# A change to a kernel

A Trainium2 kernel in raw Bass. Each change is traced through the code before it is run; then its result is given, and at the end why.

## The inputs

From the reference program:

~~~python
D_MODEL = 1024
BATCH = 1
SEQ = 2048
DEPTH = 1
HEAD_DIM = 64
ATTN_WIDTH = D_MODEL // 2
N_HEADS = ATTN_WIDTH // HEAD_DIM
N_KV_HEADS = 2
KV_GROUP = N_HEADS // N_KV_HEADS
KV_WIDTH = N_KV_HEADS * HEAD_DIM
WINDOW = 128
ATTN_BLOCK = 128
ROPE_THETA = 10000.0
NEG_INF = -1e30
LRU_WIDTH = D_MODEL - ATTN_WIDTH
LRU_BLOCKS = 8
LRU_BLOCK_DIM = LRU_WIDTH // LRU_BLOCKS
CONV_WIDTH = 4
LRU_C = 8.0
MIX_WIDTH = ATTN_WIDTH + LRU_WIDTH
IN_WIDTH = ATTN_WIDTH + 2 * KV_WIDTH + 2 * LRU_WIDTH
N_EXPERTS = 64
TOP_K = 8
N_GROUPS = 8
TOPK_GROUPS = 4
D_EXPERT = D_MODEL // 4
ROUTED_SCALE = 2.5
MOE_BLOCK = 128
ALPHA = (2.0 * DEPTH) ** 0.25
BETA = (8.0 * DEPTH) ** -0.25
NORM_EPS = 1e-5
kernel_name = "hymba_swa_rglru_moe_deepnorm"
_drawn_inputs = setup_inputs
def setup_inputs(seed: int = 0) -> dict:
    key = jax.random.key(seed)
    ks = jax.random.split(key, 32)
    L = DEPTH
    f32 = jnp.float32
    def nrm(k, shape, scale):
        return jax.random.normal(k, shape, f32) * scale
    u = jax.random.uniform(ks[8], (L, LRU_WIDTH), f32, minval=0.9, maxval=0.999)
    s = u ** (1.0 / LRU_C)
    lam = jnp.log(s) - jnp.log1p(-s)
    return {
        "x": nrm(ks[0], (BATCH, SEQ, D_MODEL), 1.0),
        "w_in": nrm(ks[1], (L, D_MODEL, IN_WIDTH), D_MODEL ** -0.5),
        "conv_w": nrm(ks[2], (L, CONV_WIDTH, LRU_WIDTH), CONV_WIDTH ** -0.5),
        "conv_b": nrm(ks[3], (L, LRU_WIDTH), 0.02),
        "w_rg": nrm(ks[4], (L, LRU_BLOCKS, LRU_BLOCK_DIM, LRU_BLOCK_DIM), LRU_BLOCK_DIM ** -0.5),
        "b_rg": nrm(ks[5], (L, LRU_WIDTH), 0.02),
        "w_ig": nrm(ks[6], (L, LRU_BLOCKS, LRU_BLOCK_DIM, LRU_BLOCK_DIM), LRU_BLOCK_DIM ** -0.5),
        "b_ig": nrm(ks[7], (L, LRU_WIDTH), 0.02),
        "lam": lam,
        "sinks": nrm(ks[9], (L, N_HEADS), 0.5),
        "g_attn": 1.0 + nrm(ks[10], (L, ATTN_WIDTH), 0.02),
        "g_lru": 1.0 + nrm(ks[11], (L, LRU_WIDTH), 0.02),
        "w_out": nrm(ks[12], (L, MIX_WIDTH, D_MODEL), MIX_WIDTH ** -0.5 * BETA),
        "ln1_g": 1.0 + nrm(ks[13], (L, D_MODEL), 0.02),
        "ln1_b": nrm(ks[14], (L, D_MODEL), 0.02),
        "w_router": nrm(ks[15], (L, D_MODEL, N_EXPERTS), D_MODEL ** -0.5),
        "e_bias": nrm(ks[16], (L, N_EXPERTS), 0.01),
        "w_gate": nrm(ks[17], (L, N_EXPERTS, D_MODEL, D_EXPERT), D_MODEL ** -0.5),
        "w_up": nrm(ks[18], (L, N_EXPERTS, D_MODEL, D_EXPERT), D_MODEL ** -0.5),
        "w_down": nrm(ks[19], (L, N_EXPERTS, D_EXPERT, D_MODEL), D_EXPERT ** -0.5 * BETA),
        "ws_gate": nrm(ks[20], (L, D_MODEL, D_EXPERT), D_MODEL ** -0.5),
        "ws_up": nrm(ks[21], (L, D_MODEL, D_EXPERT), D_MODEL ** -0.5),
        "ws_down": nrm(ks[22], (L, D_EXPERT, D_MODEL), D_EXPERT ** -0.5 * BETA),
        "ln2_g": 1.0 + nrm(ks[23], (L, D_MODEL), 0.02),
        "ln2_b": nrm(ks[24], (L, D_MODEL), 0.02),
    }
def setup_inputs(seed=0):
    import zlib
    import numpy as np
    out = dict(_drawn_inputs(seed))
    spreads = {}
    factors = {'b_rg': 4.924, 'b_ig': 4.215, 'sinks': 4.88, 'ln2_g': 2.912, 'ln2_b': 2.849}
    for name, (base, spread) in spreads.items():
        noise = np.random.default_rng([zlib.crc32(name.encode()), seed]).standard_normal(out[name].shape)
        drawn = base * np.exp(spread * noise) if base else spread * noise
        out[name] = __import__('jax').numpy.asarray(drawn.astype(out[name].dtype))
    for name, factor in factors.items():
        out[name] = (out[name] * factor).astype(out[name].dtype)
    return out
~~~

## The kernel

This version passes the check below. Parts that the changes do not touch are left out, as marked.

~~~python
from contextlib import ExitStack
import numpy as np
import concourse.bass as bass
from concourse import mybir
P = 128
D = 1024
SEQ = 2048
TILES = SEQ // P
KC = D // P
HD = 64
HEADS = 8
KVH = 2
ATT = 512
LRU = 512
LC = LRU // P
TAPS = 4
IN_W = 1792
Q_COL, KV_COL, XR_COL, YG_COL = 0, 512, 768, 1280
GROUP = 4
GT = GROUP * P
GROUPS = TILES // GROUP
EXPERTS = 64
TOP_K = 8
EGROUPS = 8
EG_SIZE = EXPERTS // EGROUPS
TOPK_GROUPS = 4
FE = 256
ROUTED_SCALE = 2.5
BLOCKS = SEQ * TOP_K // P + EXPERTS
ROW_W = D + EXPERTS
ROWS = SEQ + P
# ... lines 32 to 35 left out
W_SLOTS = 2
AHEAD = 4
EARLY = 8
HT_AHEAD = 6
# ... lines 40 to 42 left out
WORDS = BLOCKS + AHEAD
NEXT_BIT, RANK_BIT, FIRST_BIT = 6, 12, 19
F = mybir.dt.float32
FR = mybir.dt.float32r
# ... lines 47 to 78 left out
def mixer(nc, x, w_in, conv_w, conv_b, w_rg, b_rg, w_ig, b_ig, lam, sinks, g_attn, g_lru,
# ... lines 80 to 82 left out
    spent = []
    with ExitStack() as ctx:
        def sb(name, shape, dt=F):
            return ctx.enter_context(nc.sbuf_tensor(name, shape, dt))
        def sem(name):
            spent.append(nc.alloc_semaphore(name=name))
            return spent[-1]
# ... lines 90 to 192 left out
        x_in = [sem(f"x_in{i}") for i in range(GROUP)]
# ... lines 194 to 360 left out
        def _(act):
            with nc.allow_non_contiguous_dma("small constants"):
                act.dma_start(lamc, lam[0].rearrange("(c p) -> p c", p=P)).then_inc(ident_lam_in, 16)
                act.dma_start(rows[0:TAPS * LC, :], conv_w[0].rearrange("k (c p) -> (k c) p", p=P)).then_inc(rows_in, 16)
                for i, v in ((0, conv_b), (1, b_rg), (2, b_ig), (4, g_lru)):
                    at = (TAPS + i) * LC
                    act.dma_start(rows[at:at + LC, :], v[0].rearrange("(c p) -> c p", p=P)).then_inc(rows_in, 16)
                at = (TAPS + 3) * LC
# ... lines 369 to 555 left out
        def _(dve):
            def low_x(t, g):
                u = T["x", t, g]
                dve.wait_ge(xhi_s, GROUP * g + t + 1)
                at = slice(t * P, (t + 1) * P)
# ... lines 561 to 794 left out
        def _(pe):
# ... lines 796 to 917 left out
            def halves(b, g):
# ... lines 919 to 969 left out
    def wait(self, eng, sem, behind=0, per=1, of=None):
# ... lines 971 to 1006 left out
def output_and_route(nc, passed, x, w_out, ln1_g, ln1_b, w_router, e_bias, ident, before_h, mixed, ssa, ssl,
                     htab, hT_d, mask, cum, raw_gu, raw_d, wo_hi, wo_lo, early, prefetch, row_out, hT_out, wt_out, acc, kept_out, spent, ahead, load_consts):
    wohi_s, wolo_s, mixed_in = early[1:]
    s_hi, s_lo, psG, psA, shared_in, hi_s, lo_s, first_in, gu_s = ahead
    HALF = KC // 2
    used_up = []
    routes = [(t, 2) for t in range(0, TILES, 2)]
    with ExitStack() as ctx:
        def sb(name, shape, dt=F):
            return ctx.enter_context(nc.sbuf_tensor(name, shape, dt))
        def ps(name, shape):
            return ctx.enter_context(nc.psum_tensor(name, shape, F))
        def sem(name):
            used_up.append(nc.alloc_semaphore(name=name))
            return used_up[-1]
        wo = wo_view(raw_gu)
        wr = sb("wrouter", [P, KC, EXPERTS])
        before = sb("before", [P, EGROUPS, EGROUPS])
# ... lines 1025 to 1036 left out
        hT = [sb(f"hT{i}", [P, KC, P]) for i in range(2)]
# ... lines 1038 to 1161 left out
        def _(act):
            def high(n):
                act.wait_ge(mixed_in[n % 2], 16 * (n // 2 + 1))
                if n >= 2:
                    act.wait_ge(projL_s, n - 1)
                nc.scalar.activation(mT_hi[n % 2][:], mT[n % 2][:], ACT.Copy).then_inc(mhi_s, 1)
# ... lines 1168 to 1213 left out
        def _(dve):
            done = [0]
            def link(ins):
                done[0] += 1
                ins.then_inc(chain_s, 1)
                dve.wait_ge(chain_s, done[0])
# ... lines 1220 to 1269 left out
            def group_order(r):
                w = routes[r][1]
                gj = bcast(gs[:, 0:w, :], 2, EGROUPS)
                gi = bcast(gs[:, 0:w, :], 3, EGROUPS)
# ... lines 1274 to 1348 left out
        def _(pe):
# ... lines 1350 to 1367 left out
            def first_tile():
                pe.wait_ge(mhi_s, 1)
                for part, (left, right) in enumerate(passes):
                    for k in range(KC):
                        acc, k0 = (psA, 0) if k < HALF else (psL, HALF)
# ... lines 1373 to 1397 left out
            def shared_gate_up(n, parts):
                for part in parts:
                    left, right = ((mT_hi, s_hi), (mT_lo, s_hi), (mT_hi, s_lo))[part]
# ... lines 1401 to 1407 left out
                    for k in range(KC):
                        m = nc.tensor.matmul(psG[n], left[n][:, k, :], right[:, k, :],
                                             start=(part == 0 and k == 0), stop=(part == 2 - n and k == KC - 1))
                if parts[-1] == 2 - n:
                    m.then_inc(gu_s, 1)
# ... lines 1413 to 1419 left out
            shared_gate_up(0, (0, 1))
            turn(TILES - 1)
            shared_gate_up(0, (2,))
            route(TILES - 1)
# ... lines 1424 to 1432 stand in the diff
    with ExitStack() as ctx:
        def sb(name, shape, dt=F):
            return ctx.enter_context(nc.sbuf_tensor(name, shape, dt))
        def ps(name, shape):
            return ctx.enter_context(nc.psum_tensor(name, shape, F))
        def sem(name):
            return ctx.enter_context(nc.semaphore(name))
        BF = mybir.dt.bfloat16
        tri = sb("tri", [P, P], BF)
        ones = sb("ones3", [P, P], BF)
        maskb = sb("maskb", [P, TILES, EXPERTS], BF)
        cumb = sb("cumb", [P, TILES + 1, EXPERTS], BF)
# ... lines 1445 to 1451 stand in the diff
        nbi = sb("nbi", [P, EXPERTS], I32)
        nbj = sb("nbj", [P, EXPERTS], I32)
        nb = sb("nb", [P, EXPERTS])
        one = sb("one", [P, EXPERTS])
# ... lines 1456 to 1462 left out
        rank = sb("rank", [P, EXPERTS])
        bs = sb("bs", [P, EXPERTS])
        last_block = sb("last_block", [P, 2])
        bclamp = sb("bclamp", [P, 2])
# ... lines 1467 to 1481 stand in the diff
        psD = psRank[:, 0:8, :].rearrange("p t e -> p (t e)")
        psC = psO[:, 1, :]
        psH = ps("psH", [P, 512])
        psY = ps("psY", [P, 2, 512])
# ... lines 1486 to 1511 left out
        hotp_s = sem("hotp_s")
        hot_s = sem("hot_s")
        disp_s = sem("disp_s")
        idx_s = sem("idx_s")
# ... lines 1516 to 1521 stand in the diff
            return range(sum(DISPATCHED[:n]), sum(DISPATCHED[:n + 1]))
        @block.sync
        def _(sp):
            def load_hT(n):
                sp.wait_ge(hT_out[n % 2], 16 * (n // 2 + 1))
                if n >= DONE + 2:
                    sp.wait_ge(hTlo_s, n - DONE - 1)
                sp.dma_start(hT[n % 2][:], hT_d[n]).then_inc(hT_in[n % 2], 16)
            def load_h(n):
                sp.wait_ge(row_out[n % 2], 16 * (n // 2 + 1))
                if n >= 2:
                    sp.wait_ge(out_s, n - 1)
                sp.dma_start(h[n % 2][:], htab[n * P:(n + 1) * P, 0:D]).then_inc(h_in[n % 2], 16)
            def store(n):
                sp.wait_ge(out_s, n + 1)
                sp.dma_start(acc[n * P:(n + 1) * P, :], out[n % 2][:]).then_inc(acc_out[n % 2], 16)
# ... lines 1538 to 1542 left out
            sp.dma_start(htab[SEQ:ROWS, 0:D], zeros[:]).then_inc(pads_out, 16)
            sp.dma_start(htab[SEQ:ROWS, D:ROW_W], zeros[:, 0:EXPERTS]).then_inc(pads_out, 16)
            sp.dma_start(acc[SEQ:ROWS, :], zeros[:]).then_inc(pads_out, 16)
            load_hT(4)
            load_hT(5)
            prefetch_first(sp)
            for n in range(EARLY):
# ... lines 1550 to 1554 left out
                if n == EARLY - 3:
                    sp.wait_ge(gu_s, EARLY)
                    prefetch_second(sp)
            for k in range(2):
                sp.wait_ge(kept_out[k], 16 * (TILES - EARLY) // 2)
                sp.wait_ge(wt_out[k], 16 * TILES // 4)
            sp.wait_ge(pads_out, 48)
        @block.gpsimd
        def _(pool):
# ... lines 1564 to 1569 stand in the diff
            for k in range(2):
                pool.wait_ge(wt_out[k], 16 * TILES // 4)
            pool.wait_ge(idx_s, 2)
            for k in range(2):
                nc.gpsimd.tensor_copy(gi[k][:], idx[:, k:k + 1]).then_inc(gi_s, 1)
                pool.wait_ge(gi_s, k + 1)
                nc.gpsimd.indirect_dma_start(out=xg[k][:], out_offset=None, in_=htab,
                                             in_offset=bass.IndirectOffsetOnAxis(ap=gi[k][:, 0:1], axis=0)).then_inc(x_in[k], 16)
        @block.scalar
        def _(act):
            nc.scalar.activation(cumb[:], cum[:], ACT.Copy).then_inc(cast_s, 1)
            def high(n):
                act.wait_ge(hT_in[n % 2], 16 * ((n - DONE) // 2 + 1))
                if n >= DONE + 2:
                    act.wait_ge(gu_s, n - 1)
                nc.scalar.activation(hT_hi[n % 2][:], hT[n % 2][:], ACT.Copy).then_inc(hThi_s, 1)
            def silu(n):
                act.wait_ge(gu_s, n + 1)
                if n:
                    act.wait_ge(H_s, n)
                nc.scalar.activation(sg[:], psG[n % 2][:, 0:FE], ACT.Silu).then_inc(silu_s, 1)
            def high_HT(n):
# ... lines 1592 to 1594 left out
                nc.scalar.activation(HT_hi[:], psH[:, 0:FE].rearrange("p (a b) -> p a b", a=2), ACT.Copy).then_inc(HThi_s, 1)
            def places(n):
                if compared(n):
                    act.wait_ge(away_s, n // 3 + 1)
                else:
# ... lines 1600 to 1604 left out
                    for k in range(TOP_K):
                        last = nc.scalar.activation(away[n % 2][:, k, :], iota[:, 0:P], ACT.Abs, scale=-1.0, bias=dpf[:, n, k:k + 1])
                    last.then_inc(abs_s, 1)
                    act.wait_ge(abs_s, n - n // 3 + 1)
                if n >= RING:
                    act.wait_ge(disp_s, n - RING + 1)
                if compared(n):
                    nc.scalar.activation(OP[n % RING][:], away[n % 2][:], ACT.Relu, scale=token[:, n:n + 1]).then_inc(hotp_s, 1)
# ... lines 1613 to 1620 stand in the diff
                if n + 1 < EARLY:
                    silu(n + 1)
                high_HT(n)
# ... lines 1624 to 1629 stand in the diff
                if n == EARLY - 3:
                    for t in dispatched(n + 1):
                        places(t)
        @block.vector
        def _(dve):
            done = [0]
            def link(ins):
                done[0] += 1
                ins.then_inc(seq, 1)
                dve.wait_ge(seq, done[0])
            def low(n):
                dve.wait_ge(hThi_s, n - DONE + 1)
                nc.vector.tensor_tensor(hT_lo[n % 2][:], hT[n % 2][:], hT_hi[n % 2][:], ALU.subtract).then_inc(hTlo_s, 1)
            def product(n):
# ... lines 1644 to 1646 left out
                nc.vector.tensor_tensor(H[n % 2][:], sg[:], psG[n % 2][:, FE:2 * FE], ALU.mult).then_inc(H_s, 1)
            def low_HT(n):
                dve.wait_ge(HThi_s, n + 1)
                nc.vector.tensor_tensor(HT_lo[:], psH[:, 0:FE].rearrange("p (a b) -> p a b", a=2), HT_hi[:],
                                        ALU.subtract).then_inc(HTlo_s, 1)
            def finish(n):
                dve.wait_ge(y_s, n + 1)
                dve.wait_ge(h_in[n % 2], 16 * (n // 2 + 1))
                if n >= 2:
                    dve.wait_ge(acc_out[n % 2], 16 * (n // 2))
                elif n == 0:
                    dve.wait_ge(pads_out, 48)
                nc.vector.scalar_tensor_tensor(out=out[n % 2][:], in0=h[n % 2][:], scalar=ALPHA,
                                               in1=psY[:].rearrange("p a b -> p (a b)"),
                                               op0=ALU.mult, op1=ALU.add).then_inc(out_s, 1)
            def expert_starts():
                dve.wait_ge(count_s, 1)
# ... lines 1664 to 1669 stand in the diff
            def positions():
                dve.wait_ge(count_s, 3)
                nc.vector.tensor_tensor(dm, psRank[:], bcast(bst[:], 1, TILES), ALU.add).then_inc(dm_s, 1)
                dve.wait_ge(dm_s, 1)
                link(nc.vector.tensor_tensor(dm, dm, mask[:], ALU.mult))
# ... lines 1675 to 1683 left out
            def blocks(n):
                if compared(n):
                    dve.wait_ge(hotp_s, n - 1)
                    nc.vector.tensor_tensor(away[n % 2][:], bcast(iota[:, 0:P], 1, TOP_K), bcast(dpf[:, n, :], 2, P),
                                            ALU.is_equal).then_inc(away_s, 1)
                if n >= RING:
                    dve.wait_ge(disp_s, n - RING + 1)
                nc.vector.tensor_tensor(OB[n % RING][:], bcast(iota[:], 1, TOP_K), bcast(dbf[:, n, :], 2, BLOCKS),
                                        ALU.is_equal).then_inc(hot_s, 1)
            def indices():
                dve.wait_ge(disp_s, TILES + 1)
                link(nc.vector.tensor_scalar(none[:], psD[:, 0:BLOCKS], 0.0, blockno[:, 0:1], ALU.is_equal, ALU.mult))
                link(nc.vector.tensor_scalar(some[:], psD[:, 0:BLOCKS], -1.0, float(SEQ), ALU.mult, ALU.add))
                nc.vector.tensor_tensor(idx[:, 0:BLOCKS], none[:], some[:], ALU.add).then_inc(idx_s, 1)
# ... lines 1698 to 1715 left out
            def codes():
# ... lines 1717 to 1719 left out
                at = be[:, 0, :]
# ... lines 1721 to 1732 left out
            def split_low(pieces, first):
                for n, (raw, hi, lo) in enumerate(pieces):
                    dve.wait_ge(shared_hi_s, first + n + 1)
                    nc.vector.tensor_tensor(lo, raw, hi, ALU.subtract).then_inc(shared_lo_s, 1)
# ... lines 1737 to 1744 left out
            for k in range(2):
                dve.wait_ge(row_out[k], 16 * TILES // 2)
                dve.wait_ge(hT_out[k], 16 * TILES // 2)
                dve.wait_ge(kept_out[k], 16 * (TILES - EARLY) // 2)
# ... lines 1749 to 1756 left out
            for n in range(EARLY):
# ... lines 1758 to 1761 left out
                    if n + 3 < EARLY:
                        low(n + 3)
                if n < EARLY - 2:
                    for t in dispatched(n):
# ... lines 1766 to 1771 stand in the diff
                        blocks(t)
                if n == 1:
                    ranks_of_used()
                elif n in (2, 3):
# ... lines 1776 to 1781 left out
        def _(pe):
            pe.wait_ge(cast_s, 3)
            nc.tensor.matmul(psC[:, 0:EXPERTS], ones[:], cumb[:, TILES, :], start=True, stop=True).then_inc(count_s, 1)
            def row_ranks():
                pe.wait_ge(tri_s, 1)
                for hf in range(2):
                    t8 = slice(hf * 8, hf * 8 + 8)
# ... lines 1789 to 1791 left out
            def gate_up(n, parts):
                for part in parts:
                    left, right = ((hT_hi, s_hi), (hT_lo, s_hi), (hT_hi, s_lo))[part]
# ... lines 1795 to 1802 left out
                if parts[-1] == 2:
                    m.then_inc(gu_s, 1)
# ... lines 1805 to 1811 left out
            def dispatch(n):
# ... lines 1813 to 1821 left out
                m.then_inc(disp_s, 1)
            def down(n):
# ... lines 1824 to 1829 left out
                for hf in range(2):
                    for part, (left, right) in enumerate(((HT_hi, 0), (HT_hi, 1), (HT_lo, 0))):
                        if part == 2 and hf == 0:
                            pe.wait_ge(HTlo_s, n + 1)
                        for c in range(2):
                            m = nc.tensor.matmul(psY[:, hf, :], left[:, c, :], s_d[:, right, c, hf * 512:(hf + 1) * 512],
                                                 start=(part == 0 and c == 0), stop=(part == 2 and c == 1))
                m.then_inc(y_s, 1)
            def table_row():
                pe.wait_ge(be_s, 1)
                for j in range(2):
                    nc.tensor.matmul(psC[0:1, j * P:(j + 1) * P], code[:, j:j + 1], ident[:], start=True, stop=True).then_inc(row_s, 1)
# ... lines 1842 to 1845 left out
            for n in range(1, EARLY):
# ... lines 1847 to 1853 left out
                if n == EARLY - 2:
                    nc.tensor.matmul(psD[:, 0:BLOCKS], zr[:, 0:P], zr[:], start=False, stop=True, skip_group_check=True).then_inc(disp_s, 1)
                    table_row()
                if n + 2 >= EARLY:
                    down(n)
# ... lines 1859 to 1865 stand in the diff
            return ctx.enter_context(nc.sbuf_tensor(name, shape, dt))
        def ps(name, shape):
            return ctx.enter_context(nc.psum_tensor(name, shape, F))
# ... lines 1869 to 1876 stand in the diff
        xT_hi = [sb(f"xT_hi{i}", [P, KC, P], FR) for i in range(2)]
        xT_lo = [sb(f"xT_lo{i}", [P, KC, P], FR) for i in range(2)]
        sg = sb("sg5", [P, FE])
        H = [sb(f"H5_{i}", [P, FE]) for i in range(2)]
        HT_hi = sb("HT_hi", [P, FE // P, P], FR)
        HT_lo = sb("HT_lo", [P, FE // P, P], FR)
        psG = [ps(f"psG5_{i}", [P, 2 * FE]) for i in range(2)]
        psX = [ps(f"psX5_{i}", [P, HALF, P]) for i in range(2)]
        psH = ps("psH5", [P, 512])
        psY = ps("psY5", [P, 2, 512])
        gate_in, up_in, down_in = loaded
        si_s = sem("si_s")
        turned = [sem(f"turned{i}") for i in range(2)]
# ... lines 1890 to 1898 stand in the diff
        H_s = sem("H5_s")
        HTps_s = sem("HTps5_s")
        HThi_s = sem("HThi_s")
        HTlo_s = sem("HTlo_s")
# ... lines 1903 to 1905 left out
        def load(eng, ap, high):
            _, v = nc.values_load_multi_w_load_instructions(
                ap, engines=[eng.engine], min_val=0, max_val=high,
                skip_runtime_bounds_check_because="the tables hold block counts and expert numbers clamped on the chip")
            return v
        def within(v, low, high):
            return nc.s_assert_within(v, low, high, skip_runtime_bounds_check_because="the table's fields have these ranges")
        class Entry:
            def __init__(self, word):
                self.word = word
            def expert(self):
                return within(self.word & (EXPERTS - 1), 0, EXPERTS - 1)
            def next(self):
                return within((self.word >> NEXT_BIT) & (EXPERTS - 1), 0, EXPERTS - 1)
# ... lines 1920 to 1926 stand in the diff
            ap = table[0:1, first:first + n] if isinstance(first, int) else table[0:1, bass.ds(first, n)]
            return [Entry(v) for v in load(eng, ap, (1 << FIRST_BIT + 1) - 1)]
        GU_SPLITS = 2
        def parts(raw, slot):
            def piece(t, at, k):
                return t[:, bass.ds(at, 1) if not isinstance(at, int) else slice(at, at + 1), k, :].rearrange("p a k n -> p (a k) n")
            for t, hi, lo, k in ((wgu, gu_hi, gu_lo, slice(0, HALF)), (wgu, gu_hi, gu_lo, slice(HALF, KC)),
                                 (wd, d_hi, d_lo, slice(0, FE // P))):
                yield piece(t, raw, k), piece(hi, slot, k), piece(lo, slot, k)
        def when_first(eng, entry, body):
            with eng.If(entry.first() > 0):
                body()
            with eng.Else():
                eng.sem_inc(passed, 1)
# ... lines 1941 to 1944 left out
        def turns(eng, body):
            nt = eng.value_load(n_turns[0:1, 0:1], min_val=0, max_val=BLOCKS // TURN)
            with eng.Fori(0, BLOCKS // TURN // BUNCH) as j:
                with eng.If(j * BUNCH < nt):
                    with eng.Fori(0, BUNCH) as q:
# ... lines 1950 to 1952 left out
                        with eng.Else():
                            eng.sem_inc(passed, 1)
                with eng.Else():
                    eng.sem_inc(passed, 1)
            return nt
        @block.sync
        def _(sp):
            with sp.Fori(0, EXPERTS // W_SLOTS - 1) as i:
                for s in range(W_SLOTS):
                    e = i * W_SLOTS + W_SLOTS + s
                    before = sp.value_load(table[0:1, bass.ds(e + WORDS, 1)], min_val=0, max_val=EXPERTS)
                    for w, sm, dst in ((w_gate, gate_in, wgu[:, s, :, 0:FE]), (w_up, up_in, wgu[:, s, :, FE:]),
# ... lines 1965 to 1967 left out
                        else:
                            sp.wait_ge(gulo_s, 2 * before)
                        carry_wait(sp, passed)
                        sp.wait_ge(sm, e * 16)
                        carry_wait(sp, passed)
                        sp.dma_start(dst, w[0, bass.ds(e, 1)].rearrange("a (k p) n -> p (a k) n", p=P)).then_inc(sm, 16)
            for s, prefetch in enumerate((prefetch_shared, prefetch_hT)):
                before = sp.value_load(table[0:1, WORDS + EXPERTS + s:WORDS + EXPERTS + s + 1], min_val=0, max_val=EXPERTS)
                sp.wait_ge(dlo_s, before)
                carry_wait(sp, passed)
                sp.wait_ge(gulo_s, 2 * before)
                carry_wait(sp, passed)
                prefetch(sp)
            for sm in (gate_in, up_in, down_in):
                sp.wait_ge(sm, 16 * EXPERTS)
        @block.gpsimd
        def _(pool):
            def gather(b, slot, nth):
                nc.gpsimd.tensor_copy(gi[slot][:], idx[:, bass.ds(b, 1)] if not isinstance(b, int) else idx[:, b:b + 1]).then_inc(gi_s, 1)
                pool.wait_ge(gi_s, nth)
                carry_wait(pool, passed)
                nc.gpsimd.indirect_dma_start(out=xg[slot][:], out_offset=None, in_=htab,
                                             in_offset=bass.IndirectOffsetOnAxis(ap=gi[slot][:, 0:1], axis=0)).then_inc(x_in[slot], 16)
# ... lines 1991 to 1994 left out
            for k in range(2):
                pool.wait_ge(acc_out[k], 16 * EARLY // 2)
            def body(i):
                for n, s, k in steps(i):
                    pool.wait_ge(turned[1], s.n + 3)
                    pool.wait_ge(pairw_s, s.n + 3)
                    carry_wait(pool, passed)
                    gather(s.n + AHEAD, k, s.n + AHEAD + 1)
                    nc.gpsimd.tensor_copy(si[k][:], idx[:, bass.ds(s.n, 1)]).then_inc(si_s, 1)
# ... lines 2004 to 2006 left out
                    pool.wait_ge(added[1 - k], (s.turn + k) * 16)
                    carry_wait(pool, passed)
                    nc.gpsimd.indirect_dma_start(out=acc, out_offset=bass.IndirectOffsetOnAxis(ap=si[k][:, 0:1], axis=0),
                                                 in_=y[k][:], in_offset=None, compute_op=ALU.add).then_inc(added[k], 16)
            nt = turns(pool, body)
            for k in range(2):
                pool.wait_ge(x_in[k], nt * (16 * TURN // 2) + 16 * AHEAD // 2)
            carry_wait(pool, passed)
        @block.scalar
        def _(act):
            def evac_x(nth, slot):
                for h in range(2):
                    act.wait_ge(turned[h], nth)
                    nc.scalar.activation(xT_hi[slot][:, h * HALF:(h + 1) * HALF, :], psX[h][:], ACT.Copy).then_inc(xhi_s[h], 1)
            def high(src, dst, done):
# ... lines 2022 to 2034 stand in the diff
                act.wait_ge(up_in, e * 16 + 16)
                if before is not None:
                    act.wait_ge(gu_s, before)
                for src, hi, lo in list(parts(within(e & 1, 0, 1), 1 - entry.slot()))[0:2]:
                    high(src, hi, guhi_s)
            def split_down(entry, before):
                e = entry.next()
                act.wait_ge(down_in, e * 16 + 16)
                if before is not None:
                    act.wait_ge(yps_s[1], before)
                for src, hi, lo in list(parts(within(e & 1, 0, 1), 1 - entry.slot()))[2:]:
                    high(src, hi, dhi_s)
            def silu(nth, slot, products):
                act.wait_ge(gu_s, nth)
                if products is not None:
                    act.wait_ge(H_s, products)
                nc.scalar.activation(sg[:], psG[slot][:, 0:FE], ACT.Silu).then_inc(silu_s, 1)
            high(*pieces[2][0:2], dhi_s)
            when_first(act, block0, lambda: split_gate_up(block0, None))
            silu(1, 0, None)
            evac_x(2, 1)
            when_first(act, block0, lambda: split_down(block0, None))
            when_first(act, block1, lambda: split_gate_up(block1, 1))
            def body(i):
                nexts = entries(act, i * TURN + 1, TURN + 1)
                for n, s, k in steps(i):
                    s.wait(act, HTps_s)
                    nc.scalar.activation(HT_hi[:], psH[:, 0:FE].rearrange("p (a b) -> p a b", a=2), ACT.Copy).then_inc(HThi_s, 1)
# ... lines 2063 to 2066 left out
                    act.wait_ge(added[k], s.turn * 16)
                    nc.scalar.activation(y[k][:, 0:512], psY[:, 0, :], ACT.Copy).then_inc(y_s[0], 1)
# ... lines 2069 to 2071 left out
        def _(dve):
            def evac_x(h, nth, slot):
                dve.wait_ge(xhi_s[h], nth)
                at = slice(h * HALF, (h + 1) * HALF)
                nc.vector.tensor_tensor(xT_lo[slot][:, at, :], psX[h][:], xT_hi[slot][:, at, :], ALU.subtract).then_inc(xlo_s[h], 1)
# ... lines 2077 to 2088 stand in the diff
                if n == 2:
                    dve.wait_ge(dhi_s, entry.rank() + 1)
                else:
                    dve.wait_ge(guhi_s, entry.rank() * GU_SPLITS + n + 1)
                carry_wait(dve, passed)
                low(n, src, hi, lo)
            def pair_weight(entry, slot, gathered):
                dve.wait_ge(x_in[slot], gathered * 16)
                carry_wait(dve, passed)
                nc.vector.tensor_copy(pairw[slot][:], xg[slot][:, bass.ds(entry.expert() + D, 1)]).then_inc(pairw_s, 1)
            def product(nth, slot):
# ... lines 2100 to 2103 left out
                nc.vector.scalar_tensor_tensor(out=H[slot][:], in0=psG[slot][:, FE:2 * FE], scalar=pairw[slot][:],
                                               in1=sg[:], op0=ALU.mult, op1=ALU.mult).then_inc(H_s, 1)
            split_first(1)
            for h in range(2):
                evac_x(h, 1, 0)
            split_first(2)
            pair_weight(block0, 0, 1)
# ... lines 2111 to 2119 left out
            def body(i):
                nexts = entries(dve, i * TURN + 1, TURN + 1)
                for n, s, k in steps(i):
                    s.wait(dve, HThi_s)
                    nc.vector.tensor_tensor(HT_lo[:], psH[:, 0:FE].rearrange("p (a b) -> p a b", a=2), HT_hi[:],
                                            ALU.subtract).then_inc(HTlo_s, 1)
# ... lines 2126 to 2132 left out
                    dve.wait_ge(added[k], s.turn * 16)
# ... lines 2134 to 2138 left out
        def _(pe):
# ... lines 2140 to 2170 left out
            block0, block1 = entries(pe, 0, 2)
            pe.wait_ge(x_in[0], 16)
# ... lines 2173 to 2176 left out
            pe.wait_ge(x_in[1], 16)
# ... lines 2178 to 2182 left out
            pe.wait_ge(x_in[0], 32)
# ... lines 2184 to 2186 left out
            def body(i):
                words = entries(pe, i * TURN, TURN + 2)
                for n, s, k in steps(i):
# ... lines 2190 to 2194 left out
                    carry_wait(pe, passed)
                    s.wait(pe, HThi_s)
                    carry_wait(pe, passed)
                    for h in range(2):
                        for part, (left, right) in enumerate(((HT_hi, d_hi), (HT_hi, d_lo), (HT_lo, d_hi))):
                            if h == 0 and part == 2:
                                s.wait(pe, HTlo_s)
                                carry_wait(pe, passed)
                            for c in range(2):
                                m = nc.tensor.matmul(psY[:, h, :], left[:, c, :],
                                                     right[:, bass.ds(w, 1), c, h * 512:(h + 1) * 512].rearrange("p a n -> p (a n)"),
# ... lines 2206 to 2210 left out
                    carry_wait(pe, passed)
                    turn_H(1 - k)
                    pe.wait_ge(x_in[1 - k], (s.turn + k + 2) * 16 )
                    carry_wait(pe, passed)
                    for h in range(2):
# ... lines 2216 to 2222 stand in the diff
    return raw_d[:, 1, i - 4, :].rearrange("p (k n) -> p k n", k=KC)
def share_and_norm(nc, passed, ident, ln2_g, ln2_b, hT_d, acc, out, raw_gu, raw_d, shared_in, hT_in, n_turns, added):
    LATE = TILES - EARLY
    with ExitStack() as ctx:
        def sb(name, shape, dt=F):
            return ctx.enter_context(nc.sbuf_tensor(name, shape, dt))
        def ps(name, shape):
            return ctx.enter_context(nc.psum_tensor(name, shape, F))
        def sem(name):
            return ctx.enter_context(nc.semaphore(name))
        s_gu = sb("s_gu6", [P, 2, KC, 2 * FE], FR)
        s_d = sb("s_d6", [P, 2, FE // P, D], FR)
        hT = [late_view(raw_gu, raw_d, i) for i in range(HT_AHEAD)]
        hT_hi = [sb(f"hT6_hi{i}", [P, KC, P], FR) for i in range(2)]
        hT_lo = [sb(f"hT6_lo{i}", [P, KC, P], FR) for i in range(2)]
        sg = sb("sg6", [P, FE])
        H = [sb(f"H6_{i}", [P, FE]) for i in range(2)]
        HT_hi = sb("HT6_hi", [P, FE // P, P], FR)
        HT_lo = sb("HT6_lo", [P, FE // P, P], FR)
        gain = sb("gain6", [P, D])
        bias = sb("bias6", [P, D])
        nhalf = sb("nhalf6", [P, 1])
        z = sb("z6", [P, TILES, D])
# ... lines 2246 to 2254 left out
        psG = [ps(f"psG6_{i}", [P, 2 * FE]) for i in range(2)]
# ... lines 2256 to 2268 left out
        gu_s = sem("gu6_s")
# ... lines 2270 to 2334 left out
        def _(pool):
# ... lines 2336 to 2338 left out
            def link(ins):
                done[0] += 1
                ins.then_inc(small_s, 1)
                pool.wait_ge(small_s, done[0])
            def at(t):
# ... lines 2344 to 2380 left out
        def _(act):
# ... lines 2382 to 2384 left out
            def high(n):
                j = n - EARLY
                act.wait_ge(hT_in[j % HT_AHEAD], 16 * (j // HT_AHEAD + 1))
                if j >= 2:
                    act.wait_ge(gu_s, j - 1)
                nc.scalar.activation(hT_hi[n % 2][:], hT[j % HT_AHEAD], ACT.Copy).then_inc(hThi_s, 1)
# ... lines 2391 to 2524 left out
        def _(pe):
            def gate_up(n, parts):
                j = n - EARLY
                for part in parts:
                    left, right = ((hT_hi, 0), (hT_lo, 0), (hT_hi, 1))[part]
# ... lines 2530 to 2578 left out
def decoder_layer(nc, x, w_in, conv_w, conv_b, w_rg, b_rg, w_ig, b_ig, lam, sinks, g_attn, g_lru, w_out,
                  ln1_g, ln1_b, w_router, e_bias, w_gate, w_up, w_down, ws_gate, ws_up, ws_down, ln2_g, ln2_b,
                  ident_h, cos_h, sin_h, mask_h, maskf_h, before_h, tri_h, token_h, blockno_h, iota_h, out):
    mixed = nc.dram_tensor("mixed", [TILES, P, KC, P], F).ap()
    split_d = nc.dram_tensor("split_d", [2 * LC, P, 2, KC, P], F).ap()
    htab = nc.dram_tensor("htab", [ROWS, ROW_W], F).ap()
    hT_d = nc.dram_tensor("hT_d", [TILES, P, KC, P], F).ap()
    acc = nc.dram_tensor("acc", [ROWS, D], F).ap()
    with ExitStack() as ctx:
        def sb(name, shape, dt=F):
            return ctx.enter_context(nc.sbuf_tensor(name, shape, dt))
        ident = sb("ident", [P, P])
        ssa = sb("ssa", [P, TILES])
        ssl = sb("ssl", [P, TILES])
        idx = sb("idx", [P, WORDS], I32)
        table = sb("table", [1, WORDS + W_SLOTS + EXPERTS], I32)
        n_turns = sb("n_turns", [1, 1], I32)
        passed = ctx.enter_context(nc.semaphore("passed"))
        with ExitStack() as under:
            def sbu(name, shape, dt, side):
                return under.enter_context(nc.sbuf_tensor(name, shape, dt, side=side))
# ... lines 2600 to 2608 left out
        raw_gu = sb("raw_gu", [P, W_SLOTS, KC, 2 * FE])
        raw_d = sb("raw_d", [P, W_SLOTS, FE // P, D])
        early = ([ctx.enter_context(nc.semaphore(f"wo_in{i}")) for i in range(KC // 2)],
                 ctx.enter_context(nc.semaphore("wohi_s")), ctx.enter_context(nc.semaphore("wolo_s")),
                 [ctx.enter_context(nc.semaphore(f"mixed_in{i}")) for i in range(2)])
        out_weights = ExitStack()
        wo_hi, wo_lo = (out_weights.enter_context(nc.sbuf_tensor(n, [P, KC, D], FR, side="right")) for n in ("wo_hi", "wo_lo"))
        spent = mixer(nc, x, w_in, conv_w, conv_b, w_rg, b_rg, w_ig, b_ig, lam, sinks, g_attn, g_lru,
              ident, ident_h, cos_h, sin_h, mask_h, maskf_h, split_d, mixed, ssa, ssl,
              w_out, raw_gu, raw_d, wo_hi, wo_lo, shared, early)
        loaded = [ctx.enter_context(nc.semaphore(n)) for n in ("gate_in", "up_in", "down_in")]
        shared_in = ctx.enter_context(nc.semaphore("shared_in"))
        hT_in = [ctx.enter_context(nc.semaphore(f"hT6_in{i}")) for i in range(HT_AHEAD)]
        kept_out = [ctx.enter_context(nc.semaphore(f"kept_out{i}")) for i in range(2)]
        added = [ctx.enter_context(nc.semaphore(f"added{i}")) for i in range(2)]
        row_out = [ctx.enter_context(nc.semaphore(f"row_out{i}")) for i in range(2)]
        hT_out = [ctx.enter_context(nc.semaphore(f"hT_out{i}")) for i in range(2)]
        wt_out = [ctx.enter_context(nc.semaphore(f"wt_out{i}")) for i in range(2)]
        shared_hi_s = ctx.enter_context(nc.semaphore("ahead_hi_s"))
        shared_lo_s = ctx.enter_context(nc.semaphore("ahead_lo_s"))
        first_in = [ctx.enter_context(nc.semaphore(f"first_in{i}")) for i in range(2)]
        shared_gu_s = ctx.enter_context(nc.semaphore("shared_gu_s"))
# ... lines 2631 to 2634 left out
        def prefetch_hT(eng):
            for i in range(HT_AHEAD):
                eng.dma_start(late_view(raw_gu, raw_d, i), hT_d[EARLY + i]).then_inc(hT_in[i], 16)
        def prefetch_first(eng):
            load_expert(eng, w_gate, w_up, w_down, 0, 0, raw_gu, raw_d, loaded)
        def prefetch_second(eng):
            for sm in loaded:
                eng.wait_ge(sm, 16)
            load_expert(eng, w_gate, w_up, w_down, 1, 1, raw_gu, raw_d, loaded)
        place_in = ctx.enter_context(nc.semaphore("place_in"))
        gathered = ExitStack()
        with ExitStack() as routing:
            def sbr(name, shape):
                return routing.enter_context(nc.sbuf_tensor(name, shape, F))
            mask = sbr("mask", [P, TILES, EXPERTS])
            cum = sbr("cum", [P, TILES + 1, EXPERTS])
            dpf = sbr("dpf", [P, TILES, TOP_K])
            dbf = sbr("dbf", [P, TILES, TOP_K])
            consts = (sbr("trif", [P, P]), sbr("iota", [P, BLOCKS]), sbr("token", [P, 2 * TILES]), sbr("blockno", [P, 2]))
            s_hi = routing.enter_context(nc.sbuf_tensor("s_hi", [P, KC, 2 * FE], FR))
            psG0 = routing.enter_context(nc.psum_tensor("psG0", [P, 2 * FE], F))
            psO = routing.enter_context(nc.psum_tensor("psO", [P, 2, 512], F))
            ahead = (s_hi, raw_gu_lo[:, 1], [psG0[:], psO[:, 0, :]], psO, shared_in, shared_hi_s, shared_lo_s, first_in, shared_gu_s)
# ... lines 2658 to 2664 left out
            spent = output_and_route(nc, passed, x, w_out, ln1_g, ln1_b, w_router, e_bias, ident, before_h, mixed,
                             ssa[:], ssl[:], htab, hT_d, mask, cum, raw_gu, raw_d, wo_hi, wo_lo, early, prefetch_shared,
                             row_out, hT_out, wt_out, acc, kept_out, spent, ahead, load_consts)
            out_weights.close()
            xg = [gathered.enter_context(nc.sbuf_tensor(f"xg{i}", [P, ROW_W], F, side="right")) for i in range(2)]
# ... lines 2670 to 2681 stand in the diff
        share_and_norm(nc, passed, ident, ln2_g, ln2_b, hT_d, acc, out, raw_gu, raw_d, shared_in, hT_in, n_turns, added)
def shape_constants():
    f = np.float32
    inv = (10000.0 ** (-np.arange(0, HD, 2) / HD)).astype(f)
    ang = np.arange(SEQ, dtype=f)[:, None] * inv[None, :]
# ... lines 2687 to 2702 left out
_INS = ["x", "w_in", "conv_w", "conv_b", "w_rg", "b_rg", "w_ig", "b_ig", "lam", "sinks", "g_attn", "g_lru", "w_out",
        "ln1_g", "ln1_b", "w_router", "e_bias", "w_gate", "w_up", "w_down", "ws_gate", "ws_up", "ws_down",
        "ln2_g", "ln2_b"]
_OUTS = [((1, SEQ, D), "float32")]
def kernel(**inputs):
# ... lines 2708 to 2714 left out
    for name in _INS + list(consts):
        a = _np.ascontiguousarray(inputs[name] if name in inputs else consts[name])
        arrays[f"in_{name}_dram"] = a
        args.append(nc.dram_tensor(f"in_{name}_dram", a.shape, _mybir.dt.from_np(a.dtype), kind="ExternalInput").ap())
    for i, (shape, dtype) in enumerate(_OUTS):
        dt = _mybir.dt.from_np(_np.dtype(dtype))
        args.append(nc.dram_tensor(f"out_{i}_dram", shape, dt, kind="ExternalOutput").ap())
# ... lines 2722 to 2725 left out
~~~

## The check

Each version is built for the chip and then run in the instruction-level simulator with its race detector on. The run must end, and the outputs must be finite and agree with the reference within bounds. A version can fail by a data race, a semaphore race, a deadlock, NaN or inf, wrong values, a read of memory that it has not written, or a refusal by the build. The simulator fills memory that was never written with NaN and refuses most reads of bytes that still belong to an earlier tile. The race detector takes semaphore waits and drains, with what follows from them, as order. Queue order serves between TensorE's matmuls and transposes, except in the row-tile case below; on another engine it does not order a compute instruction's write after an earlier compute instruction's read, whatever the distance. It also counts as data races, when nothing orders them, two engines on one PSUM bank and 32-partition quadrant, reads included; two matmuls from different row tiles of one tiling mode into one bank and quadrant; and two Pool instructions in which different Q7 cores both read or both write the same 16 partitions, the cores being counted from each operand's start partition. A wait on an engine's compute instruction covers its earlier compute instructions. Most reads of SBUF or PSUM bytes last written under another tensor's name are refused, padding included.

## Change 1, to the kernel above

~~~diff
--- before.py
+++ after.py
@@ -1424,9 +1424,10 @@
             shared_gate_up(1, (0, 2, 1))
     return used_up
 def place_and_share(nc, ident, consts, place_in, mask, cum, dpf, dbf, table, n_turns, idx, xg, gi, gi_s, x_in,
-                    shared_in, raw_gu, raw_d, htab, hT_d, acc, prefetch_first, prefetch_second, row_out, hT_out, wt_out, kept_out, acc_out, spent, ahead):
+                    shared_in, raw_gu, raw_d, htab, hT_d, acc, prefetch_first, prefetch_second, row_out, hT_out, wt_out, kept_out, acc_out, spent, ahead, first_weights):
     s_hi, s_lo, psG, psO, _, _, _, _, gu_s = ahead
     trif, iota, token, blockno = consts
+    hT, hT_hi, hT_lo, away, split, guhi_s, gulo_s, loaded = first_weights
     DONE = 2
     DISPATCHED = (0, 2, 3, 3, 3, 3, 2, 0)
     RING = 3
@@ -1445,7 +1446,7 @@
         OP = [sb(f"OP{i}", [P, TOP_K, P], FR) for i in range(RING)]
         OB = [sb(f"OB{i}", [P, TOP_K, BLOCKS], FR) for i in range(RING)]
         zr = sb("zr", [P, BLOCKS], FR)
-        away = [sb(f"away{i}", [P, TOP_K, P]) for i in range(2)]
+        out = [sb(f"out4_{i}", [P, D]) for i in range(2)]
         none = sb("none", [P, BLOCKS])
         some = sb("some", [P, BLOCKS])
         s_d = sb("s_d", [P, 2, FE // P, D], FR)
@@ -1467,15 +1468,11 @@
         be = sb("be", [P, 4, 2])
         code = sb("code", [P, 2])
         rowi = sb("rowi", [1, 2 * P], I32)
-        hT = [sb(f"hT4_{i}", [P, KC, P]) for i in range(2)]
-        hT_hi = [sb(f"hT_hi{i}", [P, KC, P], FR) for i in range(2)]
-        hT_lo = [sb(f"hT_lo{i}", [P, KC, P], FR) for i in range(2)]
         h = [sb(f"h4_{i}", [P, D]) for i in range(2)]
         sg = sb("sg", [P, FE])
         H = [sb(f"H4_{i}", [P, FE]) for i in range(2)]
         HT_hi = sb("HT4_hi", [P, FE // P, P], FR)
         HT_lo = sb("HT4_lo", [P, FE // P, P], FR)
-        out = [sb(f"out4_{i}", [P, D]) for i in range(2)]
         dm = out[1][:].rearrange("p (t e) -> p t e", e=EXPERTS)
         zeros = out[0]
         psRank = ps("psRank", [P, TILES, EXPERTS])
@@ -1516,6 +1513,7 @@
         d_pieces = [(raw_d[:, 1, c, :], s_d[:, 0, c, :], s_d[:, 1, c, :]) for c in range(FE // P)]
         PIECES = len(d_pieces)
         block = ctx.enter_context(nc.Block())
+        halves = (slice(0, KC // 2), slice(KC // 2, KC))
         def compared(n):
             return n % 3 == 2
         def dispatched(n):
@@ -1564,6 +1562,7 @@
             for k in range(2):
                 pool.wait_ge(row_out[k], 16 * TILES // 2)
                 pool.wait_ge(hT_out[k], 16 * TILES // 2)
+                pool.wait_ge(kept_out[k], 16 * (TILES - EARLY) // 2)
             nc.gpsimd.memset(zeros[:], 0.0).then_inc(zeroed, 1)
             nc.clear_and_free_semaphores(spent)
             pool.wait_ge(pads_out, 48)
@@ -1613,8 +1612,10 @@
                 else:
                     nc.scalar.activation(OP[n % RING][:], away[n % 2][:], ACT.Relu, scale=token[:, TILES + n:TILES + n + 1],
                                          bias=token[:, n:n + 1]).then_inc(hotp_s, 1)
+            high(2)
+            for k in range(2):
+                act.wait_ge(wt_out[k], 16 * TILES // 4)
             silu(0)
-            high(2)
             for raw, hi, lo in d_pieces:
                 nc.scalar.activation(hi, raw, ACT.Copy).then_inc(shared_hi_s, 1)
             for n in range(EARLY):
@@ -1624,6 +1625,12 @@
                 if n + 3 < EARLY:
                     high(n + 3)
                 if n == EARLY - 2:
+                    act.wait_ge(gu_s, EARLY)
+                    act.wait_ge(disp_s, TILES)
+                    act.wait_ge(loaded[0], 16)
+                    act.wait_ge(loaded[1], 16)
+                    for at in halves:
+                        nc.scalar.activation(split[:, 0, at, :], raw_gu[:, 0, at, :], ACT.Copy).then_inc(guhi_s, 1)
                     continue
                 for t in dispatched(n):
                     places(t)
@@ -1664,6 +1671,7 @@
                 link(nc.vector.tensor_scalar(nbi[:], psC[:, 0:EXPERTS], float(P - 1), None, ALU.add))
                 link(nc.vector.tensor_scalar(nbj[:], nbi[:], 7, None, ALU.arith_shift_right))
                 link(nc.vector.tensor_copy(nb[:], nbj[:]))
+                link(nc.vector.tensor_scalar(nb[:, 0:1], nb[:, 0:1], 1.0, None, ALU.max))
                 link(nc.vector.tensor_tensor_scan(out=bend[:], data0=one[:], data1=nb[:], initial=0.0, op0=ALU.mult, op1=ALU.add))
                 link(nc.vector.tensor_tensor(bs[:], bend[:], nb[:], ALU.subtract))
                 link(nc.vector.tensor_scalar(bst[:], bs[:], float(P), 1.0, ALU.mult, ALU.add))
@@ -1766,6 +1774,9 @@
                         blocks(t)
                 if n == EARLY - 2:
                     indices()
+                    dve.wait_ge(guhi_s, 1)
+                    nc.vector.tensor_tensor(split[:, 1, halves[0], :], raw_gu[:, 0, halves[0], :], split[:, 0, halves[0], :],
+                                            ALU.subtract).then_inc(gulo_s, 1)
                 finish(n)
                 if n == EARLY - 3:
                     for t in dispatched(n + 1):
@@ -1859,7 +1870,7 @@
 def load_expert(eng, w_gate, w_up, w_down, expert, slot, wgu, wd, loaded):
     for w, sm, dst in zip((w_gate, w_up, w_down), loaded, (wgu[:, slot, :, 0:FE], wgu[:, slot, :, FE:], wd[:, slot])):
         eng.dma_start(dst, w[0, expert].rearrange("(k p) n -> p k n", p=P)).then_inc(sm, 16)
-def experts(nc, passed, w_gate, w_up, w_down, ident, htab, acc, table, n_turns, idx, xg, gi, gi_s, x_in, acc_out, wgu, wd, loaded, y, si, added,
+def experts(nc, passed, w_gate, w_up, w_down, ident, htab, acc, table, n_turns, idx, xg, gi, gi_s, x_in, acc_out, gu, guhi_s, gulo_s, wgu, wd, loaded, y, si, added,
             prefetch_shared, prefetch_hT):
     with ExitStack() as ctx:
         def sb(name, shape, dt=F):
@@ -1869,8 +1880,7 @@
         def sem(name):
             return ctx.enter_context(nc.semaphore(name))
         HALF = KC // 2
-        gu_hi = sb("gu_hi", [P, 2, KC, 2 * FE], FR)
-        gu_lo = sb("gu_lo", [P, 2, KC, 2 * FE], FR)
+        gu_hi, gu_lo = gu[:, :, 0], gu[:, :, 1]
         d_hi = sb("d_hi", [P, 2, FE // P, D], FR)
         d_lo = sb("d_lo", [P, 2, FE // P, D], FR)
         pairw = [sb(f"pairw{i}", [P, 1]) for i in range(2)]
@@ -1890,9 +1900,7 @@
         xhi_s = [sem(f"xhi_s{i}") for i in range(2)]
         xlo_s = [sem(f"xlo_s{i}") for i in range(2)]
         pairw_s = sem("pairw_s")
-        guhi_s = sem("guhi_s")
         dhi_s = sem("dhi_s")
-        gulo_s = sem("gulo_s")
         dlo_s = sem("dlo_s")
         gu_s = sem("gu5_s")
         silu_s = sem("silu5_s")
@@ -1920,7 +1928,7 @@
             def rank(self):
                 return within((self.word >> RANK_BIT) & (2 * EXPERTS - 1), 1, EXPERTS)
             def slot(self):
-                return within(((self.word >> RANK_BIT) + 1) & 1, 0, 1)
+                return within((self.word >> RANK_BIT) & 1, 0, 1)
             def first(self):
                 return self.word >> FIRST_BIT
         def entries(eng, first, n):
@@ -2022,13 +2030,9 @@
                 carry_wait(act, passed)
                 nc.scalar.activation(dst, src, ACT.Copy).then_inc(done, 1)
             block0, block1 = entries(act, 0, 2)
-            e = block0.expert()
-            for sm in (gate_in, up_in, down_in):
-                act.wait_ge(sm, e * 16 + 16)
-            pieces = list(parts(within(e & 1, 0, 1), 0))
-            high(*pieces[0][0:2], guhi_s)
+            act.wait_ge(down_in, 16)
+            pieces = list(parts(0, 1))
             evac_x(1, 0)
-            high(*pieces[1][0:2], guhi_s)
             def split_gate_up(entry, before):
                 e = entry.next()
                 act.wait_ge(gate_in, e * 16 + 16)
@@ -2077,12 +2081,11 @@
             def low(n, src, hi, dst):
                 nc.vector.tensor_tensor(dst, src, hi, ALU.subtract).then_inc(dlo_s if n == 2 else gulo_s, 1)
             block0, block1 = entries(dve, 0, 2)
-            pieces = list(parts(within(block0.expert() & 1, 0, 1), 0))
+            pieces = list(parts(0, 1))
             def split_first(n):
                 dve.wait_ge(*((dhi_s, 1) if n == 2 else (guhi_s, n + 1)))
                 carry_wait(dve, passed)
                 low(n, *pieces[n])
-            split_first(0)
             def split(entry, n):
                 raw = within(entry.next() & 1, 0, 1)
                 src, hi, lo = list(parts(raw, 1 - entry.slot()))[n]
@@ -2216,7 +2219,7 @@
                         pe.wait_ge(xlo_s[h], s.n + 3)
                         turn_x(1 - k, h)
             turns(pe, body)
-            nc.tensor.matmul(psG[1][:], xT_hi[1][:, 0, :], gu_hi[:, 0, 0, :], start=False, stop=True)
+            nc.tensor.matmul(psG[1][:], xT_hi[1][:, 0, :], gu_hi[:, 1, 0, :], start=False, stop=True)
 def late_view(raw_gu, raw_d, i):
     if i < 4:
         return raw_gu[:, 1, 2 * i:2 * i + 2, :].rearrange("p a b -> p (a b)").rearrange("p (k n) -> p k n", k=KC)
@@ -2670,12 +2673,26 @@
             gi = [gathered.enter_context(nc.sbuf_tensor(f"gi{i}", [P, 1], I32, side="right")) for i in range(2)]
             gi_s = gathered.enter_context(nc.semaphore("gi_s"))
             x_in = [gathered.enter_context(nc.semaphore(f"xg_in{i}")) for i in range(2)]
+            with ExitStack() as under:
+                gu = sbu("gu_split", [P, 2, 2, KC, 2 * FE], FR, "right")
+            with ExitStack() as under:
+                hT4 = [sbu(f"hT4_{i}", [P, KC, P], F, "right") for i in range(2)]
+                hT4_hi = [sbu(f"hT4_hi{i}", [P, KC, P], FR, "right") for i in range(2)]
+                hT4_lo = [sbu(f"hT4_lo{i}", [P, KC, P], FR, "right") for i in range(2)]
+                away4 = [sbu(f"away4_{i}", [P, TOP_K, P], F, "right") for i in range(2)]
+            first_split = ExitStack()
+            first_split.enter_context(nc.sbuf_tensor("held_half", [P, 2, KC, 2 * FE], FR, side="right"))
+            guhi_s = gathered.enter_context(nc.semaphore("guhi_s"))
+            gulo_s = gathered.enter_context(nc.semaphore("gulo_s"))
             acc_out = [gathered.enter_context(nc.semaphore(f"acc_out{i}")) for i in range(2)]
             place_and_share(nc, ident, consts, place_in, mask, cum, dpf, dbf, table, n_turns, idx, xg, gi, gi_s, x_in,
-                            shared_in, raw_gu, raw_d, htab, hT_d, acc, prefetch_first, prefetch_second, row_out, hT_out, wt_out, kept_out, acc_out, spent, ahead)
+                            shared_in, raw_gu, raw_d, htab, hT_d, acc, prefetch_first, prefetch_second, row_out, hT_out, wt_out, kept_out, acc_out, spent, ahead,
+                            (hT4, hT4_hi, hT4_lo, away4, gu[:, 1], guhi_s, gulo_s, loaded))
+        first_split.close()
+        gathered.enter_context(nc.sbuf_tensor("held_whole", [P, 2, 2, KC, 2 * FE], FR, side="right"))
         y = [sb(f"y5_{i}", [P, D]) for i in range(2)]
         si = [sb(f"si{i}", [P, 1], I32) for i in range(2)]
-        experts(nc, passed, w_gate, w_up, w_down, ident, htab, acc, table, n_turns, idx, xg, gi, gi_s, x_in, acc_out, raw_gu, raw_d,
+        experts(nc, passed, w_gate, w_up, w_down, ident, htab, acc, table, n_turns, idx, xg, gi, gi_s, x_in, acc_out, gu, guhi_s, gulo_s, raw_gu, raw_d,
                 loaded, y, si, added,
                 prefetch_shared_again, prefetch_hT)
         gathered.close()
~~~

### Trace

1. The hunks, in order.
- `place_and_share` takes `first_weights`: `hT`, `hT_hi`, `hT_lo`, `away`, `split`, `guhi_s`, `gulo_s`, `loaded`.
- The local `away` goes and `out4_i` is allocated in its place. The local `hT4_i`, `hT_hi`, `hT_lo` go. `halves` is added.
- Pool waits on `kept_out[k]` before the `zeros` memset.
- ACT runs `high(2)`, then `wt_out` waits, then `silu(0)`.
- ACT at n = 6: four waits, two Copies from `raw_gu[:, 0]` into `split[:, 0]`, each +1 on `guhi_s`.
- DVE clamps `nb[:, 0:1]` to at least 1. At n = 6 it subtracts into `split[:, 1, halves[0]]`, +1 on `gulo_s`.
- `experts`: `gu_hi`, `gu_lo` become views of `gu`; `guhi_s`, `gulo_s` come from outside; `slot()` flips parity; the first pieces are `parts(0, 1)`; two `high` calls, the `gate_in`/`up_in` waits and `split_first(0)` go; the last matmul reads `gu_hi[:, 1, 0, :]`.
- `decoder_layer`: `gu_split` and the eight small tiles are each allocated on the right and released; `held_half`, later `held_whole`, reserve space.

2. Layout in bytes per partition. `gu_split` is 2·2·8·512·4 = 65536; each slot is 32768. The eight small tiles are 8·128·4 = 4096 each, 32768 together. `held_half` is 2·8·512·4 = 32768. All three start from the same right-side mark, since the first two are released before the next allocation. The small tiles and `held_half` therefore cover the same half of `gu_split`. The other half is unreserved during `place_and_share`, so `split` has to be the half under `held_half`. On a side that fills downward from the top that is the upper half, `gu[:, 1]`, which is what the call passes. So `split` shares bytes with `hT4`, `hT4_hi`, `hT4_lo` and `away4`. Downward, `hT4_0` takes gu bytes 61440–65535, `hT4_1` 57344–61439, the two `hT4_hi` tiles 49152–57343. These lie in `split[:, 1]`. The `hT4_lo` tiles and `away4` fill 32768–49151, which is `split[:, 0]`.

3. ACT's Copies into `split[:, 0]` overwrite `hT_lo` and `away`. Are earlier users finished? `hT_lo` is written by DVE `low(n)` and read by PE `gate_up`. `gu_s` counts 2 from the previous phase plus tiles 2..7, so 8; `act.wait_ge(gu_s, EARLY)` covers the last read. `away[n % 2]` is read by ACT's Relu and written by DVE `is_equal` or ACT Abs. The Relu output `OP` feeds `dispatch(n)`, whose waits are left out. `DISPATCHED` sums to 16, so `disp_s` reaches 16 after `dispatch(15)`, and `act.wait_ge(disp_s, TILES)` follows the last Relu. At n = 5 ACT runs `places` for tiles 11..13 and then `dispatched(6)` = 14, 15, and DVE runs their `blocks` after `finish(5)`. All 16 are issued before the n = 6 wait, so no cycle forms.

4. The source `raw_gu[:, 0]`. `prefetch_first` adds 16 to each of `loaded`. `prefetch_second` waits each for 16 before adding the next 16. A wait for 16 on `loaded[0]` and `loaded[1]` is thus met only by expert 0's loads.

5. DVE's subtract writes `split[:, 1, 0:4]`, gu bytes 49152–57343, the two `hT_hi` tiles. It waits `guhi_s >= 1`, which follows ACT's wait `gu_s >= 8`, so the PE reads of `hT_hi` are done. It reads `split[:, 0, 0:4]`, written by the first Copy under `gu_split`. Both inputs start at partition 0 and the output is FR, the form of `split_low`. Its neighbours `indices()` and `finish(6)` touch other buffers.

6. `split_first(1)` in `experts` writes bytes 57344–65535, the `hT` tiles, last read by DVE `low(7)` and ACT `high(7)`. `gate_up(7)` consumes both results before `gu_s` is 8, and `split_first(1)` waits `guhi_s >= 2`, which comes after it. The counts agree with the old version at this point: `guhi_s` 2, `gulo_s` 1 then 2, `dhi_s` 1. The split for rank 1 waits `guhi_s >= 1·2 + n + 1` = 3, 4, met by `split_gate_up(block0)`.

7. Slot parity. Rank 1 gives `(1) & 1` = 1, matching `parts(0, 1)`; the next expert goes to `1 - 1` = 0. `d_hi[:, 1]` is written by `high(*pieces[2][0:2], dhi_s)` after `down_in >= 16`. The last matmul reads `gu_hi[:, 1, 0, :]`, which the new Copy always writes. The PE prologue, lines 2140–2186, is left out; whether it picks slots through `slot()` is not shown. The clamp gives expert 0 at least one block, so block 0 is expert 0, raw slot 0. With 16384 pairs over 64 experts, about 256 each, the clamp changes no value in the normal case. It is wrapped in `link`, so the scan reads it in order.

8. First writes into slot 0 of `gu`. That half was unreserved on the right side during `place_and_share`. ACT's `split_gate_up(block0)` writes it in `experts`, where the old local `gu_hi`, `gu_lo` also took freed space. The block boundary's ordering is not in the printed lines. Reads there follow writes under `gu_split`. The total does not grow: 32 KiB moves from left to right in `place_and_share`, and 64 KiB does so in `experts`.

9. First writes to the moved tiles. The right-side bytes below `xg` and `gi` were `wo_hi`/`wo_lo` (65536 bytes), read by PE in the projection. `load_hT(2)` waits only `hT_out[0] >= 32` among the printed lines, which covers tile 2, while the projection reads `wo` up to tile 15. Is the DMA unordered? The printed SP code shows `load_hT(4)`, `load_hT(5)`; the earlier loads and waits are in lines 1538–1542, left out. Each phase is a separate `nc.Block()`. The kernel still waits across phases on DMA semaphores (`row_out`, `hT_out`, `kept_out`), which points to engine work being joined at the boundary and DMAs being left in flight. `wo_hi`/`wo_lo` are touched by engines only in the printed lines. The Trainium skill does not say what a block end orders.

10. Shifted left tiles. With the locals removed, `out4`, `h4`, `sg`, `H4` land on other freed bytes, which DMAs of the previous phase may still read. The `zeros` memset now follows `row_out`, `hT_out` and `kept_out`. `silu(0)` writes `sg` after `wt_out >= 64`; that count, 16·16/4, fits 8 routes over 2 semaphores. `load_h(0)` writes `h[0]` after `row_out[0] >= 16` only. `out[1]` as `dm` is written by DVE after its waits on `row_out`, `hT_out`, `kept_out`. The previous phase's allocations, lines 1025–1036, are left out, so no overlap can be computed.

11. Forecast. No printed line shows a certain fault. The riskiest new access is ACT's Copy over `hT_lo` and `away`, closed by `act.wait_ge(gu_s, EARLY)` and `act.wait_ge(disp_s, TILES)`. The open risk is a data race from shifted addresses in steps 9 and 10. The version is expected to pass.

Verdict before the run: it passes the check (chance of passing: 62 in 100).

### Result

The version passed the check. It also gave the right result on a Trainium2 chip.

## Why change 1 passed

A near version read memory that it had not written, or went out of bounds:

~~~text
RuntimeError: Attempt to read data for sbuf tensor gu_split (id: 161) accessed memory that's potentially conflicting with
  - split4 (line 2682, 
~~~

From that version to this one:

~~~diff
--- before.py
+++ after.py
@@ -2675,4 +2675,6 @@
             x_in = [gathered.enter_context(nc.semaphore(f"xg_in{i}")) for i in range(2)]
             with ExitStack() as under:
+                gu = sbu("gu_split", [P, 2, 2, KC, 2 * FE], FR, "right")
+            with ExitStack() as under:
                 hT4 = [sbu(f"hT4_{i}", [P, KC, P], F, "right") for i in range(2)]
                 hT4_hi = [sbu(f"hT4_hi{i}", [P, KC, P], FR, "right") for i in range(2)]
@@ -2680,5 +2682,5 @@
                 away4 = [sbu(f"away4_{i}", [P, TOP_K, P], F, "right") for i in range(2)]
             first_split = ExitStack()
-            split4 = first_split.enter_context(nc.sbuf_tensor("split4", [P, 2, KC, 2 * FE], FR, side="right"))
+            first_split.enter_context(nc.sbuf_tensor("held_half", [P, 2, KC, 2 * FE], FR, side="right"))
             guhi_s = gathered.enter_context(nc.semaphore("guhi_s"))
             gulo_s = gathered.enter_context(nc.semaphore("gulo_s"))
@@ -2686,7 +2688,7 @@
             place_and_share(nc, ident, consts, place_in, mask, cum, dpf, dbf, table, n_turns, idx, xg, gi, gi_s, x_in,
                             shared_in, raw_gu, raw_d, htab, hT_d, acc, prefetch_first, prefetch_second, row_out, hT_out, wt_out, kept_out, acc_out, spent, ahead,
-                            (hT4, hT4_hi, hT4_lo, away4, split4, guhi_s, gulo_s, loaded))
+                            (hT4, hT4_hi, hT4_lo, away4, gu[:, 1], guhi_s, gulo_s, loaded))
         first_split.close()
-        gu = gathered.enter_context(nc.sbuf_tensor("gu_split", [P, 2, 2, KC, 2 * FE], FR, side="right"))
+        gathered.enter_context(nc.sbuf_tensor("held_whole", [P, 2, 2, KC, 2 * FE], FR, side="right"))
         y = [sb(f"y5_{i}", [P, D]) for i in range(2)]
         si = [sb(f"si{i}", [P, 1], I32) for i in range(2)]
~~~

The change writes expert 0's gate/up split in `place_and_share` and reads it in `experts`. The deciding rule comes from the check's description: most reads of bytes last written under another tensor's name are refused. The writes and the reads must therefore go through one handle.

The near version wrote through `split4`, released it, allocated `gu_split` over the same bytes and read through `gu_hi`, `gu_lo`. The first such read in the printed code is likely `split_first(1)`, which reads `gu_hi[:, 1, 4:8]`; the message does not name the instruction. It names the two tensors: a read of `gu_split` conflicting with `split4`.

The passing version creates the handle first, with `gu = sbu("gu_split", [P, 2, 2, KC, 2 * FE], FR, "right")` in a scope released at once, and passes `gu[:, 1]` as `split`. `held_half` (32768 bytes per partition) and `held_whole` (65536) only reserve the space; no instruction names them. Both Copies, both subtracts and the later matmuls use `gu_split`.

The remaining risk is that `gu[:, 1]` shares bytes with `hT4`, `hT4_hi`, `hT4_lo` and `away4`. `act.wait_ge(gu_s, EARLY)` and `act.wait_ge(disp_s, TILES)` precede the Copies, and `dve.wait_ge(guhi_s, 1)` carries that order to the subtract. The near version on a chip: not run.

The trace in hindsight. The outcome was right. Steps 3, 5 and 6 decided it: they order the overwrites of the eight small tiles, and step 5 notes the Copy is written "under `gu_split`", the name that the near version's writes lacked. Steps 1 and 2 say that `held_half` and `held_whole` reserve space, but the trace never asked why the `gu_split` handle is created first and the reserving tensors are left unused. Step 2's byte ranges rest on a guess that the right side fills downward. Steps 3, 7, 8, 9 and 10 rest on left-out lines or on what a block end orders. The pass settles the doubts about races from shifted addresses in steps 9 and 10 and the slot choice in the PE prologue in step 7.

To carry over. When a buffer is filled in one phase and read in a later phase across a release and a new allocation, check that the writes and the reads use the same tensor handle and that no other tensor, one reserving the bytes included, writes them between the fill and the reads. Also check that each tile aliased on those bytes has its last access covered by a wait or a drain, or by what follows from them, before the first write.
